# A change to a kernel

A Trainium2 kernel in Tile. Each change is traced through the code before it is run; then its result is given, and at the end why.

## The inputs

From the reference program:

~~~python
D_MODEL = 1024
BATCH = 1
SEQ = 256
DEPTH = 2
N_A_LAYERS = DEPTH // 2
N_B_LAYERS = DEPTH - N_A_LAYERS
HEAD_DIM = 64
SB_HEADS = D_MODEL // HEAD_DIM
SWA_Q_HEADS = D_MODEL // HEAD_DIM
SWA_KV_HEADS = 4
SWA_GROUP = SWA_Q_HEADS // SWA_KV_HEADS
WINDOW = 128
Q_BLOCK = 128
D_FF = 2816
ROPE_THETA = 10000.0
RMS_EPS = 1e-6
FFN_RES_SCALE = 0.5
kernel_name = "yoco_stickbreak_swa_sink_macaron"
_drawn_inputs = setup_inputs
def setup_inputs(seed: int = 0) -> dict:
    key = jax.random.key(seed)
    ks = jax.random.split(key, 20)
    f32 = jnp.float32
    def w(k, shape, fan_in):
        return jax.random.normal(k, shape, f32) * (fan_in ** -0.5)
    def gain(k, shape):
        return 1.0 + 0.02 * jax.random.normal(k, shape, f32)
    return {
        "x": jax.random.normal(ks[0], (BATCH, SEQ, D_MODEL), f32),
        "ffn1_norm": gain(ks[1], (DEPTH, D_MODEL)),
        "ffn1_w_in": w(ks[2], (DEPTH, D_MODEL, 2 * D_FF), D_MODEL),
        "ffn1_w_out": w(ks[3], (DEPTH, D_FF, D_MODEL), D_FF),
        "mix_norm": gain(ks[4], (DEPTH, D_MODEL)),
        "ffn2_norm": gain(ks[5], (DEPTH, D_MODEL)),
        "ffn2_w_in": w(ks[6], (DEPTH, D_MODEL, 2 * D_FF), D_MODEL),
        "ffn2_w_out": w(ks[7], (DEPTH, D_FF, D_MODEL), D_FF),
        "sb_w_qkv": w(ks[8], (N_A_LAYERS, D_MODEL, 3 * SB_HEADS * HEAD_DIM), D_MODEL),
        "sb_w_o": w(ks[9], (N_A_LAYERS, SB_HEADS * HEAD_DIM, D_MODEL), SB_HEADS * HEAD_DIM),
        "kv_norm": gain(ks[10], (D_MODEL,)),
        "kv_w": w(ks[11], (D_MODEL, 2 * SWA_KV_HEADS * HEAD_DIM), D_MODEL),
        "swa_w_q": w(ks[12], (N_B_LAYERS, D_MODEL, SWA_Q_HEADS * HEAD_DIM), D_MODEL),
        "swa_sinks": 0.5 * jax.random.normal(ks[13], (N_B_LAYERS, SWA_Q_HEADS), f32),
        "swa_w_o": w(ks[14], (N_B_LAYERS, SWA_Q_HEADS * HEAD_DIM, D_MODEL), SWA_Q_HEADS * HEAD_DIM),
        "final_norm": gain(ks[15], (D_MODEL,)),
    }
def setup_inputs(seed=0):
    import zlib
    import numpy as np
    out = dict(_drawn_inputs(seed))
    spreads = {}
    factors = {'ffn1_norm': 4.679,
     'mix_norm': 4.036,
     'ffn2_norm': 5.643,
     'kv_norm': 8.0,
     'swa_sinks': 31.089,
     'final_norm': 8.177}
    for name, (base, spread) in spreads.items():
        noise = np.random.default_rng([zlib.crc32(name.encode()), seed]).standard_normal(out[name].shape)
        drawn = base * np.exp(spread * noise) if base else spread * noise
        out[name] = __import__('jax').numpy.asarray(drawn.astype(out[name].dtype))
    for name, factor in factors.items():
        out[name] = (out[name] * factor).astype(out[name].dtype)
    return out
~~~

## The kernel

This version passes the check below.

~~~python
from contextlib import ExitStack
import concourse.bass as bass
import concourse.tile as tile
from concourse import bass_utils, mybir
from concourse.masks import make_identity
from concourse._compat import with_exitstack
F32 = mybir.dt.float32
F32R = mybir.dt.float32r
BF16 = mybir.dt.bfloat16
AF = mybir.ActivationFunctionType
ALU = mybir.AluOpType
AX = mybir.AxisListType
P = 128
D = 1024
KD = D // P
NT = 2
S = NT * P
DFF = 2816
KF = DFF // P
HD = 64
H = 16
KVH = 4
EPS = 1e-6
NEG = -1.0e30
Y_A = (3600, 3900, 3100)
Y_FREE = 900
Y_KV = 700
Y_UA = 4100
Y_UB = (4500, 4500)
Y_QK = 1000
G_TP = 3
Y_QT = (4000, 1200)
Y_KT = 3500
Y_O = 3700
Y_INTO = 2000
Y_B = (1700, 2300, 2200, 1500)
Y_ST = (3500, 1500, 700)
Y_SG = (700, 600)
Y_SQ0 = 300
Y_SQ = 1700
Y_POW = 500
Y_NAT = (3000, 2500)
PAIRS = 5
RAWS = 3
PIECE = 512
EVERY = 1000
SOLO = 0
TAIL = 4
ORDER_O = [((0, 1, 2, 3), (0, 1, 2, 3, 4, 5)), ((4, 5, 6, 7), (0, 1, 2, 3, 4, 5))]
ORDER_OB = [((0, 1, 2, 3), (0, 1, 2, 3, 4, 5)), ((4, 5, 6, 7), (0, 1, 2, 3, 4, 5))]
V1_AT = 3
HOLD = 0
TAIL_N = 8
N_KV = 1
ORDER_FFN = [(t, [k]) for k in range(KF - TAIL_N) for t in range(NT)] + [(t, list(range(KF - TAIL_N, KF))) for t in range(NT)]
@with_exitstack
def kernel_body(
    ctx: ExitStack,
    tc: tile.TileContext,
    x, ffn1_norm, ffn1_w_in, ffn1_w_out, mix_norm, ffn2_norm, ffn2_w_in, ffn2_w_out,
    sb_w_qkv, sb_w_o, kv_norm, kv_w, swa_w_q, swa_sinks, swa_w_o, final_norm,
    rope, out,
):
    nc = tc.nc
    PE, ACT, DVE, POOL = nc.tensor, nc.scalar, nc.vector, nc.gpsimd
    def sb(name, bufs, **kw):
        return ctx.enter_context(tc.tile_pool(name=name, bufs=bufs, **kw))
    ctx.enter_context(tc.manual_schedule(engines={getattr(mybir.EngineType, e) for e in ("PE", "Activation", "DVE", "Pool")}))
    const = sb("const", 1)
    hpool = sb("hpool", 1)
    npool = sb("npool", 2)
    xtp = sb("xtp", 1)
    rawp = sb("rawp", RAWS)
    pairp = sb("pairp", PAIRS)
    kvp = sb("kvp", 1)
    psum = sb("psum", 3, space=bass.MemoryType.PSUM)
    def bank(name):
        return psum.tile([P, 512], F32, name=name, tag="bank", bufs=6)
    def tp(name):
        return psum.tile([P, 512], F32, name=name, tag="tp", bufs=2)
    class Weave:
        def __init__(self):
            self.time, self.chains, self.inside, self.critical = 0.0, [], False, 0
        def spend(self, ns):
            self.time += ns
            if not self.inside:
                for c in list(self.chains):
                    while c in self.chains and c[0] <= self.time:
                        self.step(c)
                stream.pump()
        def step(self, c):
            was, self.inside = self.inside, True
            try:
                c[0] = self.time + next(c[1])
            except StopIteration:
                self.chains.remove(c)
            self.inside = was
        def start(self, gen):
            c = [self.time, gen]
            self.chains.append(c)
            self.step(c)
            return c
        def wait_for(self, cond):
            while not cond():
                c = min(self.chains, key=lambda c: c[0])
                self.time = max(self.time, c[0])
                self.step(c)
                if not self.inside:
                    stream.pump()
        def wait(self, *cs):
            self.wait_for(lambda: not any(c in self.chains for c in cs))
        def until(self, *cs):
            while any(c in self.chains for c in cs):
                yield 200
    class Stream:
        def __init__(self):
            self.plan, self.tiles = [], []
            self.loads, self.taken, self.free = 0, 0, [0.0] * PAIRS
            self.work, self.next, self.hold = None, 0.0, False
        def add(self, src, a, b, uses):
            self.plan.append((src, a, b, uses))
        def load(self, most=1000):
            while self.loads < most and self.loads < len(self.plan) and self.loads < len(self.tiles) + RAWS - (self.work is not None):
                src, a, b, uses = self.plan[self.loads]
                raw = None
                if src is not None:
                    raw = rawp.tile([P, a, b], F32, name="raw", tag="raw")
                    if self.loads == 1:
                        for i in range(0, a, 2):
                            nc.sync.dma_start(out=raw[:, i:i + 2], in_=src[:, i:i + 2])
                    elif self.loads:
                        nc.sync.dma_start(out=raw, in_=src)
                self.plan[self.loads] = (raw, a, b, uses)
                self.loads += 1
        def split(self, n):
            raw, a, b, uses = self.plan[n]
            hi = pairp.tile([P, a, b], F32R, name="w_hi", tag="hi")
            lo = pairp.tile([P, a, b], F32R, name="w_lo", tag="lo")
            self.tiles.append([hi, lo, uses])
            if raw is None:
                return
            r, h_, l_ = [w.rearrange("p a b -> p (a b)") for w in (raw, hi, lo)]
            prev = None
            if n == 0:
                for i in range(0, a * b, PIECE):
                    now = slice(i, i + PIECE)
                    ACT.copy(out=h_[:, now], in_=r[:, now])
                    POOL.tensor_sub(out=l_[:, now], in0=r[:, now], in1=h_[:, now].bitcast(F32))
                    yield
                return
            for i in range(0, a * b + PIECE, PIECE):
                if prev:
                    eng = POOL if i == PIECE and n >= SOLO and not weave.critical else DVE
                    eng.tensor_sub(out=l_[:, prev], in0=r[:, prev], in1=h_[:, prev].bitcast(F32))
                if i < a * b:
                    prev = slice(i, i + PIECE)
                    ACT.copy(out=h_[:, prev], in_=r[:, prev])
                    yield
        def piece(self, now=True):
            if self.work is None:
                if not self.free or len(self.tiles) == len(self.plan) or (not now and self.free[0] > weave.time):
                    return False
                self.free.pop(0)
                self.load()
                self.work = self.split(len(self.tiles))
            try:
                next(self.work)
            except StopIteration:
                self.work = None
                self.load()
            return True
        def pump(self):
            while not self.hold and self.next <= weave.time and self.piece(False):
                self.next = max(self.next, weave.time - 1500) + EVERY
            self.next = max(self.next, weave.time - 1500)
        def take(self):
            n = self.taken
            self.taken += 1
            while len(self.tiles) <= n or (len(self.tiles) == n + 1 and self.work is not None):
                assert self.piece(), "no room for the next weight tile"
            return self.tiles[n]
        def used(self, tile_):
            tile_[2] -= 1
            if tile_[2] == 0:
                self.free.append(weave.time + Y_FREE)
    weave, stream = Weave(), Stream()
    busy = [0]
    def room(n):
        return busy[0] + n <= 6
    def grab(n):
        while not room(n):
            yield 200
        busy[0] += n
    def mm(ps, lhsT, rhs, start, stop):
        PE.matmul(ps, lhsT=lhsT, rhs=rhs, start=start, stop=stop, skip_group_check=True)
    def cols(n, passes=1):
        weave.spend(passes * max(n, 256) / 2.4)
    hT = hpool.tile([P, KD, S], F32, name="hT")
    hN = hpool.tile([P, NT, D], F32, name="hN")
    grow = const.tile([64, P], F32, name="grow")
    gcol = const.tile([P, 64], F32, name="gcol")
    norms = [(ffn1_norm, 16), (mix_norm, 16), (ffn2_norm, 16), (kv_norm, 8)]
    def gain_rows(i):
        vec, n = norms[i]
        src = vec.rearrange("l (m p) -> (l m) p", p=P) if n == 16 else vec.rearrange("(m p) -> m p", p=P)
        nc.sync.dma_start(out=grow[16 * i:16 * i + n, :], in_=src)
    def gain(i, layer=0):
        return gcol[:, 16 * i + 8 * layer:16 * i + 8 * layer + 8]
    xs = x[0].rearrange("(t p) d -> p t d", p=P)
    def load_x(c):
        nc.sync.dma_start(out=hN[:, :, 256 * c:256 * c + 256], in_=xs[:, :, 256 * c:256 * c + 256])
    gain_rows(0)
    load_x(0)
    ident = const.tile([P, P], F32, name="ident")
    make_identity(nc, ident)
    identb = const.tile([P, P], BF16, name="identb")
    POOL.tensor_copy(out=identb, in_=ident)
    mhalf = const.tile([P, 1], F32, name="mhalf")
    POOL.memset(mhalf, -0.5)
    def triangle(name, base, sign, value, dt):
        f = const.tile([P, P], F32, name=name + "_f", tag="tri_f", bufs=2)
        POOL.memset(f, 0.0)
        POOL.affine_select(out=f, in_=f, compare_op=ALU.is_ge, fill=value, base=base,
                           pattern=[[-sign, P]], channel_multiplier=sign)
        m = const.tile([P, P], dt, name=name)
        POOL.tensor_copy(out=m, in_=f)
        return m
    mask_sb = triangle("mask_sb", -1, -1, NEG, BF16)
    mask_win = const.tile([P, S], F32, name="mask_win")
    POOL.memset(mask_win, 0.0)
    for i, (base, sign) in enumerate(((-1, -1), (0, 1))):
        POOL.affine_select(out=mask_win[:, i * P:(i + 1) * P], in_=mask_win[:, i * P:(i + 1) * P],
                           compare_op=ALU.is_ge, fill=NEG, base=base, pattern=[[-sign, P]],
                           channel_multiplier=sign)
    ntri = triangle("ntri", -1, -1, -1.0, F32R)
    onesf = const.tile([P, P], F32, name="onesf", tag="tri_f", bufs=2)
    POOL.memset(onesf, -1.0)
    ones = const.tile([P, P], F32, name="ones")
    POOL.memset(ones, 1.0)
    nones = const.tile([P, P], F32R, name="nones")
    POOL.tensor_copy(out=nones, in_=onesf)
    def half(j):
        return slice(j * 512, (j + 1) * 512)
    class Norm:
        def __init__(self, xT_, g):
            self.xh, self.xl = xT_
            self.g, self.made = g, [None] * KD
            self.acc = npool.tile([P, 2, S], F32, name="sq_acc", tag="sq_acc", bufs=1)
            self.rb = npool.tile([P, S], F32, name="rb", tag="rb")
            self.root = None
        def square(self, k):
            sq = self.acc if k == 0 else npool.tile([P, 2, S], F32, name="sq", tag="sq")
            ACT.activation(out=sq, in_=hT[:, k:k + 2], func=AF.Square, scale=1.0 / 32.0)
            if k:
                (DVE if k == KD - 2 else POOL).tensor_add(out=self.acc, in0=self.acc, in1=sq)
            if k == KD - 2:
                self.root = weave.start(self.roots())
        def roots(self):
            yield Y_ST[0]
            ps = bank("mean")
            for t in range(NT):
                for i in range(2):
                    mm(ps[:, t:t + 1], self.acc[:, i, t * P:(t + 1) * P], ones[:, 0:1], t + i == 0, i == 1)
            base = npool.tile([P, NT], F32, name="base", tag="base")
            DVE.tensor_scalar(out=base, in0=ps[:, 0:NT], scalar1=EPS, scalar2=None, op0=ALU.add)
            self.rs = npool.tile([P, NT], F32, name="rs", tag="rs")
            POOL.tensor_tensor(out=self.rs, in0=base, in1=mhalf.to_broadcast([P, NT]), op=ALU.pow)
            weave.critical = 0
            yield Y_ST[1]
            diag = npool.tile([P, S], F32, name="diag", tag="diag", bufs=1)
            for t in range(NT):
                ts_ = slice(t * P, (t + 1) * P)
                DVE.tensor_scalar(out=diag[:, ts_], in0=ident, scalar1=self.rs[:, t:t + 1], scalar2=None, op0=ALU.mult)
            yield Y_ST[2]
            ps = bank("root")
            for t in range(NT):
                ts_ = slice(t * P, (t + 1) * P)
                mm(ps[:, ts_], ones, diag[:, ts_], t == 0, t == 1)
            cols(S, 4)
            DVE.tensor_copy(out=self.rb, in_=ps[:, 0:S])
    def scaled_parts(xh, xl, g, k):
        ACT.mul(out=xh[:, k], in_=hT[:, k], mul=g[:, k:k + 1])
        DVE.scalar_tensor_tensor(out=xl[:, k], in0=hT[:, k], scalar=g[:, k:k + 1], in1=xh[:, k].bitcast(F32),
                                 op0=ALU.mult, op1=ALU.subtract)
    def split_to(hi, lo, src):
        ACT.copy(out=hi, in_=src)
        DVE.tensor_sub(out=lo, in0=src, in1=hi.bitcast(F32))
    def transposes(ps, srcs):
        for i, src in enumerate(srcs):
            PE.transpose(out=ps[:, i * P:(i + 1) * P], in_=src, identity=ident)
            cols(P)
    def quarters(ps):
        return ps.rearrange("p (a b) -> p a b", a=4)
    def mm3(ps, w, k, sl, xh, xl, first, last, stand):
        for i, (wp, xp) in enumerate(((w[0], xh), (w[1], xh), (w[0], xl))):
            pair = (wp[:, k, sl], xp) if stand else (xp, wp[:, k, sl])
            mm(ps, *pair, first and i == 0, last and i == 2)
        stream.used(w)
        cols(ps.shape[-1], 3)
    def new_xT(pool, name):
        return (pool.tile([P, KD, S], F32R, name=name + "_h", bufs=1),
                pool.tile([P, KD, S], F32R, name=name + "_l", bufs=1))
    def by_k(w):
        return w.rearrange("(k p) n -> p k n", p=P)
    every = slice(None)
    def dense512(ps, t, xT_, made, w):
        xh, xl = xT_
        ts_ = slice(t * P, (t + 1) * P)
        for k in range(KD):
            weave.wait(made[k])
            mm3(ps, w[k // 4], k % 4, every, xh[:, k, ts_], xl[:, k, ts_], k == 0, k == KD - 1, False)
    def dense_T(ps, pair, fs, norm, by_k=False):
        jk = [(j, k) for j in range(2) for k in range(KD)]
        for j, k in sorted(jk, key=lambda x: x[1]) if by_k else jk:
            weave.wait(norm.made[k])
            mm3(ps[:, j * S:(j + 1) * S], pair[j], k, fs, norm.xh[:, k], norm.xl[:, k],
                j == 0 and k == 0, k == KD - 1, True)
    def plan512(wv, c):
        for i in range(2):
            stream.add(wv[:, 4 * i:4 * i + 4, c:c + 512], 4, 512, 8)
    def plan256(wv, c):
        stream.add(wv[:, :, c:c + 256], KD, 256, 16)
    def plan_out(w, uses=16):
        wv = by_k(w)
        for k in range(0, wv.shape[1], 2):
            stream.add(wv[:, k:k + 2, :], 2, D, uses)
    def plan_ffn(w_in, w_out, then=None, uses=16):
        wv = by_k(w_in)
        for n, c in enumerate(range(0, DFF, 256)):
            if n == N_KV and then:
                then()
            plan256(wv, c)
            plan256(wv, DFF + c)
        plan_out(w_out, uses)
    def plan_all():
        plan_ffn(ffn1_w_in[0], ffn1_w_out[0])
        wv = by_k(sb_w_qkv[0])
        plan512(wv, 2 * D)
        for g in range(4):
            if g == V1_AT:
                plan512(wv, 2 * D + 512)
            plan256(wv, 256 * g)
            plan256(wv, D + 256 * g)
        if V1_AT == 4:
            plan512(wv, 2 * D + 512)
        plan_out(sb_w_o[0])
        plan_ffn(ffn2_w_in[0], ffn2_w_out[0])
        stream.add(None, KD, S, 2 * KD)
        plan_ffn(ffn1_w_in[1], ffn1_w_out[1], lambda: plan512(by_k(kv_w), 0))
        plan512(by_k(swa_w_q[0]), 0)
        plan512(by_k(swa_w_q[0]), 512)
        plan_out(swa_w_o[0])
        plan_ffn(ffn2_w_in[1], ffn2_w_out[1], uses=8)
    def out_proj(ah, al, nk, scale, norm, order, ready):
        acc, wt = {}, {}
        def mms(k, m):
            if k not in wt:
                wt[k] = wt[k + 1] = stream.take()
            weave.wait(*ready(k))
            if m // 2 not in acc:
                weave.wait_for(lambda: room(1))
                busy[0] += 1
                acc[m // 2] = bank(f"acc{m // 2}")
            mm3(acc[m // 2][:, m % 2 * S:(m % 2 + 1) * S], wt[k], k % 2, slice(m * P, (m + 1) * P),
                ah[:, k], al[:, k], k == 0 and m % 2 == 0, k == nk - 1, True)
        def finish(i):
            ms = slice(2 * i, 2 * i + 2)
            DVE.scalar_tensor_tensor(out=hT[:, ms], in0=two(acc[i]), scalar=scale, in1=hT[:, ms],
                                     op0=ALU.mult, op1=ALU.add)
            busy[0] -= 1
            weave.critical = 1
            for m in (2 * i, 2 * i + 1):
                scaled_parts(norm.xh, norm.xl, norm.g, m)
            norm.square(2 * i)
            return
            yield
        for ms, ks in order:
            for k in ks:
                for m in ms:
                    mms(k, m)
        stream.next += HOLD
        for i in range(KD // 2):
            for k in range(ks[-1] + 1, nk):
                for m in (2 * i, 2 * i + 1):
                    mms(k, m)
            norm.made[2 * i] = norm.made[2 * i + 1] = weave.start(finish(i))
        return norm
    def out_last(ah, al, scale, g):
        acc, done = [None, None], [[], []]
        wt = {}
        hg = [hT.rearrange("p k s -> p (k s)")[:, t * D:(t + 1) * D] for t in range(NT)]
        def mms(t, k, halves=(0, 1)):
            if k not in wt:
                wt[k] = wt[k + 1] = stream.take()
            if acc[t] is None:
                acc[t] = [bank(f"acc{t}{j}") for j in range(2)]
            ts_ = slice(t * P, (t + 1) * P)
            for j in halves:
                mm3(acc[t][j], wt[k], k % 2, half(j), ah[:, k, ts_], al[:, k, ts_], k == 0, k == KF - 1, False)
        def finish(t):
            ssq = npool.tile([P, 2], F32, name="ssq", tag="ssq")
            for j in range(2):
                while j not in done[t]:
                    yield 50
                hs = hN[:, t, half(j)]
                DVE.scalar_tensor_tensor(out=hs, in0=acc[t][j], scalar=scale, in1=hs, op0=ALU.mult, op1=ALU.add)
                sq = npool.tile([P, 512], BF16, name="sq_n", tag="sq")
                ACT.activation(out=sq, in_=hs, func=AF.Square, scale=1.0 / 32.0, accum_out=ssq[:, j:j + 1])
                DVE.tensor_mul(out=hg[t][:, half(j)], in0=hs, in1=g[:, half(j)])
                weave.critical = 1
            yield Y_SQ
            base = npool.tile([P, 1], F32, name="base", tag="base1")
            DVE.scalar_tensor_tensor(out=base, in0=ssq[:, 0:1], scalar=EPS, in1=ssq[:, 1:2],
                                     op0=ALU.add, op1=ALU.add)
            rstd = npool.tile([P, 1], F32, name="rstd", tag="rstd")
            POOL.tensor_tensor(out=rstd, in0=base, in1=mhalf, op=ALU.pow)
            weave.critical = 0
            yield Y_POW
            for j in range(2):
                hs = hg[t][:, half(j)]
                if j == 0:
                    DVE.tensor_scalar(out=hs, in0=hs, scalar1=rstd, scalar2=None, op0=ALU.mult)
                else:
                    ACT.mul(out=hs, in_=hs, mul=rstd)
                nc.sync.dma_start(out=out[0, t * P:(t + 1) * P, half(j)], in_=hs)
        chains = []
        for t, ks in ORDER_FFN:
            last = ks[-1] == KF - 1
            for k in ks[:-2] if last else ks:
                mms(t, k)
            if last:
                for j in range(2):
                    for k in ks[-2:]:
                        mms(t, k, (j,))
                    done[t].append(j)
                    if j == 0:
                        chains.append(weave.start(finish(t)))
        return chains
    def ffn(pool, norm, then=None, first=None):
        hh = pool.tile([P, KF, S], F32R, name="aT_h")
        hl = pool.tile([P, KF, S], F32R, name="aT_l")
        def act_T(f, ps):
            yield from weave.until(norm.root)
            sg = pool.tile([P, 2 * S], F32, name="sg", tag="sg", bufs=2)
            DVE.tensor_mul(out=two(sg), in0=two(ps), in1=norm.rb.unsqueeze(1).to_broadcast([P, 2, S]))
            ACT.activation(out=sg[:, 0:S], in_=sg[:, 0:S], func=AF.Silu)
            yield Y_SG[0]
            POOL.tensor_mul(out=sg[:, 0:S], in0=sg[:, 0:S], in1=sg[:, S:2 * S])
            yield Y_SG[1]
            split_to(hh[:, f], hl[:, f], sg[:, 0:S])
            yield 700
        for n in range(KF // 2):
            if n == N_KV and then:
                then()
            ps = [None, None]
            if n or first is None:
                pair = [stream.take(), stream.take()]
            else:
                ps = [bank("gu_ps") for _ in range(2)]
                pair = []
                for j in range(2):
                    for k in range(KD):
                        if j == 0:
                            first(k)
                        if k == 0:
                            pair.append(stream.tiles[0] if j == 0 else stream.take())
                        for b in range(2):
                            mm3(ps[b][:, j * S:(j + 1) * S], pair[j], k, slice(b * P, (b + 1) * P), norm.xh[:, k],
                                norm.xl[:, k], j == 0 and k == 0, k == KD - 1, True)
            for b in range(2):
                if ps[b] is None:
                    ps[b] = tp("gu_ps")
                    dense_T(ps[b], pair, slice(b * P, (b + 1) * P), norm, n + b == 0)
                c = weave.start(act_T(2 * n + b, ps[b]))
        return hh, hl, lambda k: [c] if k == KF - 1 else []
    xT = new_xT(xtp, "xT")
    def av(ops, par, w, v):
        rs = slice(par * HD, (par + 1) * HD)
        for i in range(2):
            vs = v(i)
            mm(ops[rs, i * S:(i + 1) * S], vs[0], w[:, i * S:(i + 1) * S], i == 0, False)
            mm(ops[rs, i * S + P:(i + 1) * S], vs[1], w[:, 512 + i * P:512 + (i + 1) * P], False, i == 1)
            cols(384, 4)
    def two(ap):
        return ap.rearrange("p (i q) -> p i q", i=2)
    def twice(m):
        return m.unsqueeze(1).to_broadcast([P, 2, P])
    def stick_breaking(pool, oh, ol, norm):
        v = [hN[:, t] for t in range(NT)]
        table = []
        def value(j, t, ps):
            yield from weave.until(norm.root)
            ACT.mul(out=v[t][:, 512 * j:512 * (j + 1)], in_=ps, mul=norm.rs[:, t:t + 1])
            have.append(j)
        def values(j):
            w = [stream.take(), stream.take()]
            for t in range(NT):
                ps = bank("v_ps") if j == 0 else tp("v_ps")
                dense512(ps, t, xT, norm.made, w)
                weave.start(value(j, t, ps))
        ops = [None] * 4
        have = []
        def heads(g, par, qT, kT):
            n = 2 * g + par
            if n >= 2:
                yield from weave.until(chains[n - 2])
            rs = slice(par * HD, (par + 1) * HD)
            yield from grab(2)
            z0, z1 = bank("z0"), bank("z1")
            for i in range(2):
                mm(z0[:, i * S:(i + 1) * S], kT[rs, i, 0:P], qT[rs, i, :], i == 0, False)
            for i in range(2):
                mm(z1[:, i * P:(i + 1) * P], kT[rs, i, P:S], qT[rs, i, P:S], i == 0, False)
            mm(two(z0)[:, :, 0:P], identb, twice(mask_sb), False, False)
            mm(two(z1[:, 0:S]), identb, twice(mask_sb), False, True)
            cols(768, 4)
            cols(512)
            e = pool.tile([P, 768], F32, name="e")
            if not table:
                table.append(ACT.preload_act_table_set("natural_log_exp_and_others"))
            parts = ((z0, e[:, 0:512]), (z1[:, 0:S], e[:, 512:768]))
            for zp, ep in parts:
                ACT.activation(out=ep, in_=zp, func=AF.Abs)
            ACT.activation(out=e, in_=e, func=AF.Exp, scale=-1.0)
            ACT.activation(out=e, in_=e, func=AF.Ln, bias=1.0)
            yield Y_A[0]
            for zp, ep in parts:
                DVE.scalar_tensor_tensor(out=ep, in0=zp, scalar=0.0, in1=ep, op0=ALU.max, op1=ALU.add)
            sh = pool.tile([P, 768], F32R, name="sp_h")
            sl = pool.tile([P, 768], F32R, name="sp_l")
            DVE.tensor_copy(out=sh, in_=e)
            DVE.tensor_sub(out=sl, in0=e, in1=sh.bitcast(F32))
            yield Y_A[1]
            for s_ in (sh, sl):
                mm(z0, ntri, s_[:, 0:512], False, False)
                mm(two(z0)[:, :, P:S], nones, two(s_[:, 512:768]), False, s_ is sl)
                mm(z1[:, 0:S], ntri, s_[:, 512:768], False, s_ is sl)
                cols(1024)
            for zp, ep in parts:
                ACT.activation(out=ep, in_=zp, func=AF.Exp)
            busy[0] -= 2
            yield Y_A[2]
            while len(have) < 2 * (g // 2 + 1):
                yield 200
            if par == 0:
                if g < 3:
                    yield from grab(1)
                ops[g] = (bank if g < 3 else tp)("o_ps")
            else:
                yield from weave.until(chains[n - 1])
            av(ops[g], par, e, lambda i: [v[t][:, (4 * g + 2 * i + par) * HD:(4 * g + 2 * i + par + 1) * HD]
                                          for t in range(NT)])
            if par == 1:
                split_to(oh[:, 2 * g:2 * g + 2], ol[:, 2 * g:2 * g + 2], two(ops[g]))
                busy[0] -= g < 3
                yield Y_O
        chains = []
        values(0)
        for g in range(4):
            if g == V1_AT:
                values(1)
            pair = (stream.take(), stream.take())
            qT = pool.tile([P, 2, S], F32, name="qT")
            kT = pool.tile([P, 2, S], F32, name="kT")
            for b in range(2):
                ps = tp("qk_ps")
                dense_T(ps, pair, slice(b * P, (b + 1) * P), norm)
                weave.wait(norm.root)
                DVE.scalar_tensor_tensor(out=qT[:, b], in0=ps[:, 0:S], scalar=0.125, in1=norm.rb,
                                         op0=ALU.mult, op1=ALU.mult)
                DVE.tensor_mul(out=kT[:, b], in0=ps[:, S:2 * S], in1=norm.rb)
            for par in range(2):
                chains.append(None)
                chains[-1] = weave.start(delayed(Y_QK + Y_UA * par, heads(g, par, qT, kT)))
        if V1_AT == 4:
            values(1)
        return chains
    def delayed(ns, gen):
        yield ns
        yield from gen
    def rotary(dst, tmp, src, t, table, nh):
        cos = rp[:, t, table].unsqueeze(1).to_broadcast([P, nh, HD])
        sin = rp[:, t, table + 1].unsqueeze(1).to_broadcast([P, nh, HD])
        DVE.tensor_mul(out=tmp[:, :, 0:32], in0=src[:, :, 32:64], in1=sin[:, :, 0:32])
        DVE.tensor_mul(out=tmp[:, :, 32:64], in0=src[:, :, 0:32], in1=sin[:, :, 32:64])
        DVE.tensor_mul(out=dst, in0=src, in1=cos)
        DVE.tensor_add(out=dst, in0=dst, in1=tmp)
    kT_s = kvp.tile([P, KVH, S], F32, name="kT_s")
    v_s = kvp.tile([P, NT, KVH * HD], F32, name="v_s")
    def shared_kv(g, norm):
        xkv = stream.take()
        def into():
            yield Y_INTO
            for k in range(KD):
                scaled_parts(*xkv[0:2], g, k)
                yield Y_KV
        def keys(t, ps):
            yield from weave.until(norm.root)
            rs = norm.rs[:, t:t + 1]
            ACT.mul(out=v_s[:, t], in_=ps[:, 256:512], mul=rs)
            room = hN[:, t]
            kr = room[:, 0:512].rearrange("p (n a d) -> p n a d", n=KVH, a=2)
            tmp, k_ = [room[:, c:c + 256].rearrange("p (n d) -> p n d", n=KVH) for c in (512, 768)]
            ACT.mul(out=room[:, 768:1024], in_=ps[:, 0:256], mul=rs)
            yield 700
            rotary(kr[:, :, 0, :], tmp, k_, t, 0, KVH)
            DVE.tensor_copy(out=kr[:, :, 1, :], in_=kr[:, :, 0, :])
            yield Y_KT
            tps = tp("kT_ps")
            transposes(tps, [kr[:, g].rearrange("p a d -> p (a d)") for g in range(KVH)])
            ACT.copy(out=kT_s[:, :, t * P:(t + 1) * P], in_=quarters(tps))
        mine = weave.start(into())
        def products():
            w = [stream.take(), stream.take()]
            weave.wait(mine)
            for t in range(NT):
                ps = tp("kv_ps")
                dense512(ps, t, xkv[0:2], norm.made, w)
                for _ in range(KD):
                    stream.used(xkv)
                weave.start(keys(t, ps))
        return products
    def sliding_window(pool, oh, ol, norm):
        qT = pool.tile([P, KD, S], F32, name="qT_s", bufs=1)
        def queries(j, t, ps):
            qr = pool.tile([P, 8, HD], F32, name="qr")
            tmp = pool.tile([P, 8, HD], F32, name="qr_t", bufs=1)
            q_ = pool.tile([P, 8, HD], F32, name="q_", bufs=1)
            yield from weave.until(norm.root)
            ACT.mul(out=q_.rearrange("p n d -> p (n d)"), in_=ps, mul=norm.rs[:, t:t + 1])
            rotary(qr, tmp, q_, t, 2, 8)
            yield Y_QT[0]
            tps = tp("qT_ps")
            transposes(tps, [qr[:, 2 * i:2 * i + 2].rearrange("p a d -> p (a d)") for i in range(4)])
            ACT.copy(out=qT[:, 4 * j:4 * j + 4, t * P:(t + 1) * P], in_=quarters(tps))
            yield Y_QT[1]
        ops = [None] * 4
        pts = {}
        def heads(g, par, qs):
            n = 2 * g + par
            yield from weave.until(*qs)
            while n >= 3 and n - 3 not in pts:
                yield 200
            rs = slice(par * HD, (par + 1) * HD)
            yield from grab(2)
            z0, z1 = bank("zs0"), bank("zs1")
            for i in range(2):
                mm(z0[:, i * S:(i + 1) * S], qT[rs, 2 * g + i, P:S], kT_s[rs, g, :], i == 0, False)
            for i in range(2):
                mm(z1[:, i * P:(i + 1) * P], qT[rs, 2 * g + i, 0:P], kT_s[rs, g, 0:P], i == 0, False)
            cols(768, 4)
            heads_ = [4 * g + 2 * i + par for i in range(2)]
            m = pool.tile([P, 4], F32, name="m", bufs=4)
            e = pool.tile([P, 768], F32, name="es_p", bufs=3)
            views = [(i, z0[:, i * S:(i + 1) * S], e[:, i * S:(i + 1) * S], mask_win) for i in range(2)]
            views += [(2 + i, z1[:, i * P:(i + 1) * P], e[:, 512 + i * P:512 + (i + 1) * P], mask_win[:, P:S])
                      for i in range(2)]
            for i, src, dst, mask in views:
                DVE.tensor_tensor_reduce(out=dst, in0=src, in1=mask, scale=1.0,
                                         scalar=sinks[:, heads_[i % 2]:heads_[i % 2] + 1],
                                         op0=ALU.add, op1=ALU.max, accum_out=m[:, i:i + 1])
            busy[0] -= 2
            nm = pool.tile([P, 4], F32, name="nm", bufs=4)
            DVE.tensor_scalar(out=nm, in0=m, scalar1=-1.0, scalar2=None, op0=ALU.mult)
            es = pool.tile([P, 4], F32, name="es", bufs=4)
            sk = sinks[:, heads_[0]:heads_[1] + 1:2].unsqueeze(1).to_broadcast([P, 2, 2])
            DVE.tensor_tensor(out=two(es), in0=sk, in1=two(m), op=ALU.subtract)
            yield Y_B[0]
            sm = pool.tile([P, 4], F32, name="sm", bufs=4)
            for i, src, dst, mask in views:
                ACT.activation(out=dst, in_=dst, func=AF.Exp, bias=nm[:, i:i + 1], accum_out=sm[:, i:i + 1])
            ACT.activation(out=es, in_=es, func=AF.Exp)
            yield Y_B[1]
            DVE.tensor_add(out=sm, in0=sm, in1=es)
            DVE.reciprocal(out=sm, in_=sm)
            for i, src, dst, mask in views:
                DVE.tensor_scalar(out=dst, in0=dst, scalar1=sm[:, i:i + 1], scalar2=None, op0=ALU.mult)
            yield Y_B[2]
            yield from grab(2)
            pt = [bank(f"pt{i}") for i in range(2)]
            for i in range(2):
                q0 = slice(512 + i * P, 512 + (i + 1) * P)
                k0, k1 = slice(i * S, i * S + P), slice(i * S + P, (i + 1) * S)
                PE.transpose(out=pt[0][:, k0], in_=e[:, q0], identity=ident)
                PE.transpose(out=pt[0][:, k1], in_=e[:, k0], identity=ident)
                PE.transpose(out=pt[1][:, i * P:(i + 1) * P], in_=e[:, k1], identity=ident)
                cols(768)
            w = pool.tile([P, 768], F32, name="ws")
            ACT.copy(out=w[:, 0:512], in_=pt[0])
            DVE.tensor_copy(out=w[:, 512:768], in_=pt[1][:, 0:S])
            busy[0] -= 2
            pts[n] = True
            yield Y_B[3]
            if par == 0:
                if g < G_TP:
                    yield from grab(1)
                ops[g] = (bank if g < G_TP else tp)("os_ps")
            else:
                yield from weave.until(chains[n - 1])
            av(ops[g], par, w, lambda i: [v_s[:, t, g * HD:(g + 1) * HD] for t in range(NT)])
            if par == 1:
                split_to(oh[:, 2 * g:2 * g + 2], ol[:, 2 * g:2 * g + 2], two(ops[g]))
                busy[0] -= g < G_TP
                yield Y_O
        qs = {}
        chains = []
        for j in range(2):
            w = [stream.take(), stream.take()]
            for t in range(NT):
                ps = bank("q_ps") if j == 0 else tp("q_ps")
                dense512(ps, t, xT, norm.made, w)
                qs[j, t] = weave.start(queries(j, t, ps))
            for n in range(4 * j, 4 * j + 4):
                chains.append(None)
                chains[-1] = weave.start(delayed(Y_UB[j] * (n % 4), heads(n // 2, n % 2, (qs[j, 0], qs[j, 1]))))
        return chains
    def phase(fn, bufs=2):
        with tc.tile_pool(name="phase", bufs=bufs, reuse_waits="tile") as pool:
            return fn(pool)
    def one(pool, name):
        return pool.tile([P, KD, S], F32R, name=name, bufs=1)
    plan_all()
    stream.load(1)
    w0 = by_k(ffn1_w_in[0])
    for c in range(4):
        if c:
            load_x(c)
        nc.sync.dma_start(out=stream.plan[0][0][:, 2 * c:2 * c + 2], in_=w0[:, 2 * c:2 * c + 2, 0:256])
    stream.load()
    def gains(n):
        ps = tp("gain_ps")
        PE.transpose(out=ps[:, 0:n], in_=grow[0:n, :], identity=ident[0:n, 0:n])
        DVE.tensor_copy(out=gcol[:, 0:n], in_=ps[:, 0:n])
    norm = Norm(xT, gain(0))
    begun = []
    def begin(k):
        c = (k + 1) // 2
        if c in begun or c == 4:
            return
        begun.append(c)
        stream.piece()
        ps = tp("x_ps")
        ks = (2 * c, 2 * c + 1)
        transposes(ps, [hN[:, t, k * P:(k + 1) * P] for k in ks for t in range(NT)])
        if c == 0:
            gains(16)
        DVE.tensor_copy(out=hT[:, 2 * c:2 * c + 2], in_=two(ps))
        for k in ks:
            scaled_parts(norm.xh, norm.xl, norm.g, k)
            norm.made[k] = None
        if c == 3:
            stream.taken = 1
            stream.hold = False
            weave.start(squares())
    def squares():
        for k in range(0, KD, 2):
            yield Y_SQ0
            norm.square(k)
    stream.hold = True
    sinks = const.tile([P, H], F32, name="sinks")
    rp = const.tile([P, NT, 4, HD], F32, name="rp")
    for i in range(1, 4):
        gain_rows(i)
    nc.sync.dma_start(out=sinks, in_=swa_sinks[0].unsqueeze(0).to_broadcast([P, H]))
    nc.sync.dma_start(out=rp, in_=rope.rearrange("(t p) c d -> p t c d", p=P))
    def ffn_phase(norm, g, then=None, first=None):
        def run(pool):
            hh, hl, ready = ffn(pool, norm, then, first)
            if first:
                gains(56)
            return out_proj(hh, hl, KF, 0.5, Norm(xT, g), [(range(KD), range(KF - TAIL))], ready)
        return phase(run, 1)
    def mix_phase(norm, mix, g, order):
        def run(pool):
            oh, ol = one(pool, "o_h"), one(pool, "o_l")
            chains = mix(pool, oh, ol, norm)
            return out_proj(oh, ol, KD, 1.0, Norm(xT, g), order, lambda k: chains[2 * (k // 2):2 * (k // 2) + 2])
        return phase(run)
    norm = ffn_phase(norm, gain(1), first=begin)
    norm = mix_phase(norm, stick_breaking, gain(2), ORDER_O)
    norm = ffn_phase(norm, gain(0, 1))
    norm = ffn_phase(norm, gain(1, 1), then=shared_kv(gain(3), norm))
    norm = mix_phase(norm, sliding_window, gain(2, 1), ORDER_OB)
    def last_phase(pool):
        g_fin = kT_s.rearrange("p g s -> p (g s)")
        nc.sync.dma_start(out=g_fin, in_=final_norm.unsqueeze(0).to_broadcast([P, D]))
        def natural():
            yield Y_NAT[0]
            for t in range(NT):
                for j in range(2):
                    ps = bank("h_ps")
                    transposes(ps, [hT[:, k, t * P:(t + 1) * P] for k in range(4 * j, 4 * j + 4)])
                    ACT.copy(out=hN[:, t, half(j)], in_=ps)
                    yield Y_NAT[1]
        def begin_natural():
            nat.append(weave.start(natural()))
        nat = []
        hh, hl, ready = ffn(pool, norm, begin_natural)
        weave.wait(*nat, *ready(KF - 1))
        weave.wait(*out_last(hh, hl, 0.5, g_fin))
    phase(last_phase, 1)
_INS = ['x', 'ffn1_norm', 'ffn1_w_in', 'ffn1_w_out', 'mix_norm', 'ffn2_norm', 'ffn2_w_in', 'ffn2_w_out',
        'sb_w_qkv', 'sb_w_o', 'kv_norm', 'kv_w', 'swa_w_q', 'swa_sinks', 'swa_w_o', 'final_norm']
_OUTS = [((1, S, D), 'float32')]
def _rope():
    import numpy as np
    half = HD // 2
    inv = (10000.0 ** (-np.arange(half, dtype=np.float64) / half)).astype(np.float32)
    ang = (np.arange(S, dtype=np.float32)[:, None] * inv[None, :]).astype(np.float64)
    cos = np.concatenate([np.cos(ang)] * 2, axis=1)
    sin = np.concatenate([-np.sin(ang), np.sin(ang)], axis=1)
    return np.ascontiguousarray(np.stack([cos, sin, cos / 8, sin / 8], axis=1).astype(np.float32))
def kernel(**inputs):
    import numpy as _np
    import concourse.bacc as _bacc
    import concourse.tile as _tile
    from concourse import mybir as _mybir
    from concourse.bass_utils import run_bass_kernel_spmd as _run
    nc = _bacc.Bacc("TRN2", target_bir_lowering=False, num_devices=1)
    arrays, args = {}, []
    given = [(name, inputs[name]) for name in _INS] + [("rope", _rope())]
    for name, a in given:
        a = _np.ascontiguousarray(a)
        arrays[f"in_{name}_dram"] = a
        args.append(nc.dram_tensor(f"in_{name}_dram", a.shape, _mybir.dt.from_np(a.dtype), kind="ExternalInput").ap())
    for i, (shape, dtype) in enumerate(_OUTS):
        dt = _mybir.dt.from_np(_np.dtype(dtype))
        args.append(nc.dram_tensor(f"out_{i}_dram", shape, dt, kind="ExternalOutput").ap())
    with _tile.TileContext(nc, schedule_with_timeline_sim=True) as tc:
        kernel_body(tc, *args)
    r = _run(nc, [arrays], core_ids=[0])
    return r.results[0]["out_0_dram"]
~~~

## The check

Each version is built for the chip and then run in the instruction-level simulator with its race detector on. The run must end, and the outputs must be finite and agree with the reference within bounds. A version can fail by a data race, a semaphore race, a deadlock, NaN or inf, wrong values, a read of memory that it has not written, or a refusal by the build. The simulator fills memory that was never written with NaN and refuses most reads of bytes that still belong to an earlier tile. Tile gives a tile its slot at its first write; tiles of one tag take their slots in the order in which the code first writes them, while other ready work may be reordered; a deadlock over slots is found when the kernel is built.

## Change 1, to the kernel above

~~~diff
--- before.py
+++ after.py
@@ -34,7 +34,7 @@
 Y_O = 3700
 Y_INTO = 2000
 Y_B = (1700, 2300, 2200, 1500)
-Y_ST = (3500, 1500, 700)
+Y_ST = (5000, 1500, 700)
 Y_SG = (700, 600)
 Y_SQ0 = 300
 Y_SQ = 1700
@@ -50,6 +50,8 @@
 ORDER_OB = [((0, 1, 2, 3), (0, 1, 2, 3, 4, 5)), ((4, 5, 6, 7), (0, 1, 2, 3, 4, 5))]
 V1_AT = 3
 HOLD = 0
+WARM = 10
+WARM2 = 4
 TAIL_N = 8
 N_KV = 1
 ORDER_FFN = [(t, [k]) for k in range(KF - TAIL_N) for t in range(NT)] + [(t, list(range(KF - TAIL_N, KF))) for t in range(NT)]
@@ -142,8 +144,8 @@
             r, h_, l_ = [w.rearrange("p a b -> p (a b)") for w in (raw, hi, lo)]
             prev = None
             if n == 0:
-                for i in range(0, a * b, PIECE):
-                    now = slice(i, i + PIECE)
+                for i in range(0, a * b, b):
+                    now = slice(i, i + b)
                     ACT.copy(out=h_[:, now], in_=r[:, now])
                     POOL.tensor_sub(out=l_[:, now], in0=r[:, now], in1=h_[:, now].bitcast(F32))
                     yield
@@ -209,36 +211,46 @@
     xs = x[0].rearrange("(t p) d -> p t d", p=P)
     def load_x(c):
         nc.sync.dma_start(out=hN[:, :, 256 * c:256 * c + 256], in_=xs[:, :, 256 * c:256 * c + 256])
-    gain_rows(0)
-    load_x(0)
+    for c in range(2):
+        nc.sync.dma_start(out=hN[:, :, c * P:(c + 1) * P], in_=xs[:, :, c * P:(c + 1) * P])
+        if c == 0:
+            gain_rows(0)
+    warm = const.tile([P, 1], BF16, name="warm")
+    DVE.memset(warm, 1.0)
+    ACT.preload_act_table_set("silu_and_others")
+    def warm_up(n):
+        ps = bank("warm_ps")
+        for i in range(n):
+            mm(ps[:, 0:S], warm.to_broadcast([P, P]), warm.to_broadcast([P, S]), i == 0, i == n - 1)
+    warm_up(WARM)
     ident = const.tile([P, P], F32, name="ident")
     make_identity(nc, ident)
     identb = const.tile([P, P], BF16, name="identb")
-    POOL.tensor_copy(out=identb, in_=ident)
+    DVE.tensor_copy(out=identb, in_=ident)
     mhalf = const.tile([P, 1], F32, name="mhalf")
-    POOL.memset(mhalf, -0.5)
+    DVE.memset(mhalf, -0.5)
     def triangle(name, base, sign, value, dt):
         f = const.tile([P, P], F32, name=name + "_f", tag="tri_f", bufs=2)
-        POOL.memset(f, 0.0)
+        DVE.memset(f, 0.0)
         POOL.affine_select(out=f, in_=f, compare_op=ALU.is_ge, fill=value, base=base,
                            pattern=[[-sign, P]], channel_multiplier=sign)
         m = const.tile([P, P], dt, name=name)
-        POOL.tensor_copy(out=m, in_=f)
+        DVE.tensor_copy(out=m, in_=f)
         return m
     mask_sb = triangle("mask_sb", -1, -1, NEG, BF16)
     mask_win = const.tile([P, S], F32, name="mask_win")
-    POOL.memset(mask_win, 0.0)
+    DVE.memset(mask_win, 0.0)
     for i, (base, sign) in enumerate(((-1, -1), (0, 1))):
         POOL.affine_select(out=mask_win[:, i * P:(i + 1) * P], in_=mask_win[:, i * P:(i + 1) * P],
                            compare_op=ALU.is_ge, fill=NEG, base=base, pattern=[[-sign, P]],
                            channel_multiplier=sign)
     ntri = triangle("ntri", -1, -1, -1.0, F32R)
     onesf = const.tile([P, P], F32, name="onesf", tag="tri_f", bufs=2)
-    POOL.memset(onesf, -1.0)
+    DVE.memset(onesf, -1.0)
     ones = const.tile([P, P], F32, name="ones")
-    POOL.memset(ones, 1.0)
+    DVE.memset(ones, 1.0)
     nones = const.tile([P, P], F32R, name="nones")
-    POOL.tensor_copy(out=nones, in_=onesf)
+    DVE.tensor_copy(out=nones, in_=onesf)
     def half(j):
         return slice(j * 512, (j + 1) * 512)
     class Norm:
@@ -439,8 +451,9 @@
     def ffn(pool, norm, then=None, first=None):
         hh = pool.tile([P, KF, S], F32R, name="aT_h")
         hl = pool.tile([P, KF, S], F32R, name="aT_l")
+        acts = []
         def act_T(f, ps):
-            yield from weave.until(norm.root)
+            yield from weave.until(norm.root, *acts[:f - 1])
             sg = pool.tile([P, 2 * S], F32, name="sg", tag="sg", bufs=2)
             DVE.tensor_mul(out=two(sg), in0=two(ps), in1=norm.rb.unsqueeze(1).to_broadcast([P, 2, S]))
             ACT.activation(out=sg[:, 0:S], in_=sg[:, 0:S], func=AF.Silu)
@@ -458,21 +471,19 @@
             else:
                 ps = [bank("gu_ps") for _ in range(2)]
                 pair = []
-                for j in range(2):
-                    for k in range(KD):
-                        if j == 0:
-                            first(k)
-                        if k == 0:
-                            pair.append(stream.tiles[0] if j == 0 else stream.take())
-                        for b in range(2):
-                            mm3(ps[b][:, j * S:(j + 1) * S], pair[j], k, slice(b * P, (b + 1) * P), norm.xh[:, k],
-                                norm.xl[:, k], j == 0 and k == 0, k == KD - 1, True)
+                first(ps, pair)
+                pair.append(stream.take())
+                for k in range(KD):
+                    for b in range(2):
+                        mm3(ps[b][:, S:2 * S], pair[1], k, slice(b * P, (b + 1) * P), norm.xh[:, k],
+                            norm.xl[:, k], False, k == KD - 1, True)
             for b in range(2):
                 if ps[b] is None:
                     ps[b] = tp("gu_ps")
                     dense_T(ps[b], pair, slice(b * P, (b + 1) * P), norm, n + b == 0)
-                c = weave.start(act_T(2 * n + b, ps[b]))
-        return hh, hl, lambda k: [c] if k == KF - 1 else []
+                acts.append(None)
+                acts[-1] = weave.start(act_T(2 * n + b, ps[b]))
+        return hh, hl, lambda k: [acts[k]]
     xT = new_xT(xtp, "xT")
     def av(ops, par, w, v):
         rs = slice(par * HD, (par + 1) * HD)
@@ -487,7 +498,7 @@
         return m.unsqueeze(1).to_broadcast([P, 2, P])
     def stick_breaking(pool, oh, ol, norm):
         v = [hN[:, t] for t in range(NT)]
-        table = []
+        ACT.preload_act_table_set("natural_log_exp_and_others")
         def value(j, t, ps):
             yield from weave.until(norm.root)
             ACT.mul(out=v[t][:, 512 * j:512 * (j + 1)], in_=ps, mul=norm.rs[:, t:t + 1])
@@ -516,8 +527,6 @@
             cols(768, 4)
             cols(512)
             e = pool.tile([P, 768], F32, name="e")
-            if not table:
-                table.append(ACT.preload_act_table_set("natural_log_exp_and_others"))
             parts = ((z0, e[:, 0:512]), (z1[:, 0:S], e[:, 512:768]))
             for zp, ep in parts:
                 ACT.activation(out=ep, in_=zp, func=AF.Abs)
@@ -538,6 +547,8 @@
                 cols(1024)
             for zp, ep in parts:
                 ACT.activation(out=ep, in_=zp, func=AF.Exp)
+            if n == 7:
+                ACT.preload_act_table_set("silu_and_others")
             busy[0] -= 2
             yield Y_A[2]
             while len(have) < 2 * (g // 2 + 1):
@@ -622,6 +633,7 @@
         return products
     def sliding_window(pool, oh, ol, norm):
         qT = pool.tile([P, KD, S], F32, name="qT_s", bufs=1)
+        ACT.preload_act_table_set("natural_log_exp_and_others")
         def queries(j, t, ps):
             qr = pool.tile([P, 8, HD], F32, name="qr")
             tmp = pool.tile([P, 8, HD], F32, name="qr_t", bufs=1)
@@ -670,6 +682,8 @@
             for i, src, dst, mask in views:
                 ACT.activation(out=dst, in_=dst, func=AF.Exp, bias=nm[:, i:i + 1], accum_out=sm[:, i:i + 1])
             ACT.activation(out=es, in_=es, func=AF.Exp)
+            if n == 7:
+                ACT.preload_act_table_set("silu_and_others")
             yield Y_B[1]
             DVE.tensor_add(out=sm, in0=sm, in1=es)
             DVE.reciprocal(out=sm, in_=sm)
@@ -725,33 +739,50 @@
     for c in range(4):
         if c:
             load_x(c)
-        nc.sync.dma_start(out=stream.plan[0][0][:, 2 * c:2 * c + 2], in_=w0[:, 2 * c:2 * c + 2, 0:256])
+        for ks in (slice(2 * c, 2 * c + 2),) if c else (slice(0, 1), slice(1, 2)):
+            nc.sync.dma_start(out=stream.plan[0][0][:, ks], in_=w0[:, ks, 0:256])
     stream.load()
     def gains(n):
         ps = tp("gain_ps")
         PE.transpose(out=ps[:, 0:n], in_=grow[0:n, :], identity=ident[0:n, 0:n])
         DVE.tensor_copy(out=gcol[:, 0:n], in_=ps[:, 0:n])
     norm = Norm(xT, gain(0))
-    begun = []
     def begin(k):
-        c = (k + 1) // 2
-        if c in begun or c == 4:
-            return
-        begun.append(c)
+        ps = xps.pop(k)
+        DVE.tensor_copy(out=hT[:, k], in_=ps[:, 0:S])
+        ACT.mul(out=norm.xh[:, k], in_=hT[:, k], mul=norm.g[:, k:k + 1])
         stream.piece()
-        ps = tp("x_ps")
-        ks = (2 * c, 2 * c + 1)
-        transposes(ps, [hN[:, t, k * P:(k + 1) * P] for k in ks for t in range(NT)])
-        if c == 0:
-            gains(16)
-        DVE.tensor_copy(out=hT[:, 2 * c:2 * c + 2], in_=two(ps))
-        for k in ks:
-            scaled_parts(norm.xh, norm.xl, norm.g, k)
-            norm.made[k] = None
-        if c == 3:
-            stream.taken = 1
-            stream.hold = False
-            weave.start(squares())
+        DVE.scalar_tensor_tensor(out=norm.xl[:, k], in0=hT[:, k], scalar=norm.g[:, k:k + 1],
+                                 in1=norm.xh[:, k].bitcast(F32), op0=ALU.mult, op1=ALU.subtract)
+    xps = {}
+    def turn(k):
+        xps[k] = (tp if k % 2 else bank)("x_ps")
+        transposes(xps[k], [hN[:, t, k * P:(k + 1) * P] for t in range(NT)])
+    def first_products(ps, pair):
+        for k in range(KD):
+            if k == 0:
+                gains(16)
+                turn(0)
+                turn(1)
+                begin(0)
+                warm_up(WARM2)
+            if k + 1 < KD:
+                begin(k + 1)
+            if k == 0:
+                pair.append(stream.tiles[0])
+            wh, wl = pair[0][0:2]
+            for w, xp in ((wh, norm.xh), (wh, norm.xl), (wl, norm.xh)):
+                for b in range(2):
+                    mm(ps[b][:, 0:S], w[:, k, b * P:(b + 1) * P], xp[:, k], k == 0 and w is wh and xp is norm.xh,
+                       k == KD - 1 and w is wl)
+            cols(S, 6)
+            if k + 2 < KD:
+                turn(k + 2)
+        for _ in range(2 * KD):
+            stream.used(pair[0])
+        stream.taken = 1
+        stream.hold = False
+        weave.start(squares())
     def squares():
         for k in range(0, KD, 2):
             yield Y_SQ0
@@ -776,7 +807,7 @@
             chains = mix(pool, oh, ol, norm)
             return out_proj(oh, ol, KD, 1.0, Norm(xT, g), order, lambda k: chains[2 * (k // 2):2 * (k // 2) + 2])
         return phase(run)
-    norm = ffn_phase(norm, gain(1), first=begin)
+    norm = ffn_phase(norm, gain(1), first=first_products)
     norm = mix_phase(norm, stick_breaking, gain(2), ORDER_O)
     norm = ffn_phase(norm, gain(0, 1))
     norm = ffn_phase(norm, gain(1, 1), then=shared_kv(gain(3), norm))
~~~

### Trace

1. The diff in order.
   - `Y_ST[0]` goes from 3500 to 5000. `WARM` and `WARM2` are added.
   - `split(0)` steps by `b` = 256 instead of 512.
   - The first x chunk is loaded as two 128-column DMAs. `warm` (bf16 [P,1]), a table preload and `warm_up` (tag `bank`) are added. Constant memsets and copies move from Pool to DVE.
   - `act_T` waits for earlier acts, and `ready` returns `[acts[k]]`.
   - The first FFN products move into `first_products`, `turn` and `begin` (tags `bank` and `tp`).
   - Table preloads are placed at the phase edges. The first weight DMA is split.

2. Input coverage. The two new DMAs write `hN` columns 0:128 and 128:256. The later loop `if c: load_x(c)` writes 256:1024. For c = 0 the raw weight gets `slice(0, 1)` and `slice(1, 2)`, then 2:4, 4:6 and 6:8. Every k of `raw` and every column of `hN` is written before use.

3. Warm-up operands. `DVE.memset(warm, 1.0)` fills all 128 rows of the single column. `warm.to_broadcast([P, P])` is a step-0 read within that column with one partition step in dim 0. Both operands are bf16 and the output is 256 fp32 columns, half a bank. The Trainium skill, TensorE page, gives the step range of fast weight load as -1023 to 1024, so 0 lies inside it. `warm_ps` is never read, so only PE holds it. `mm` is defined above the call.

4. Constants. Does `tri_f` with two slots lock? The writers are `mask_sb_f`, `ntri_f`, then `onesf`. `onesf` needs the first slot, whose last reader is the DVE copy to `mask_sb`, earlier on the same queue. DVE waits on Pool for `affine_select`, and Pool waits only on earlier DVE memsets, so there is no cycle. The dtypes are fp32, bf16 and F32R in SBUF, all legal for DVE.

5. Splitting weight 0. A 2048-element row in steps of 256 gives 8 pieces, piece k being exactly `[:, k]`. `begin(0)` to `begin(7)` call `stream.piece()` eight times, and `hold` is True, so `pump` adds none. In trip k = 0, `begin(0)` and `begin(1)` precede the products. In trip 3, `begin(4)` precedes products 3, whose piece came in trip 2. In trip 7 no begin is due, and piece 7 came in trip 6. The generator is suspended after its eighth yield; `take()` with `taken = 1` finishes it, then runs `split(1)` to the end. Hi and lo exist before every read.

6. Use counts. `plan256` gives 16 uses. The new code calls `used` 2·8 = 16 times on tile 0, and the second half calls `mm3` 16 times on `pair[1]`. Each frees once.

7. Accumulation flags. For each `ps[b]`, start is true only at k = 0 with `wh` and `xh`. The Trainium skill, PSUM page, says this clears the bits of the whole bank. The half S:2S then begins with start False after the first half is complete, finds clear bits and overwrites. The two b groups lie in different banks. The three products are wh·xh, wh·xl and wl·xh, the same set as before.

8. Slots in the start. Tag `bank` is first written in this order: warm, x0, warm again, gu0, gu1, x2, x4, x6. Could x4 or x6 wait on gu? The warm slots free on PE alone, and x0 frees after the DVE copy in `begin(0)`. At most gu0, gu1 and one or two x tiles are live out of 6, and slots come from the free pool. Tag `tp` carries gain, x1, x3, x5, x7; `turn(3)` follows `begin(1)`, and each copy out is issued before the slot is needed again. `turn(k+2)` follows `begin(k+1)` throughout, and `xps.pop(k)` always finds its entry.

9. Gains. `gains(16)` is issued before `begin(0)` reads `norm.g`. Its DVE copy precedes the ACT read, which Tile orders. Rows 16:56 are used only by `gains(56)`.

10. Does the longer `Y_ST` move the root product behind a PE write that waits on it? In the first FFN `squares` starts at t = 0 and the fourth square falls at about 1280. Roots step at about 6400, 8000 and 8960. The j = 1 products end at 5120, and f = 2 and f = 3 (tag `tp`) fill 5120 to 15360. The f = 4 write needs the `act_T(2)` multiply, due near 11500, so it is already issued. In the later FFNs f = 0 and f = 1 take `tp` until about 10670 after root start. The root is issued at about 8200 and the multiplies by about 8800. The margin is thinner but positive. In `values(0)`, the two `v_ps` plus mean and root are 4 banks of 6.

11. Act chaining. `acts.append(None)` precedes `weave.start`. For f = 0, `acts[:-1]` of `[None]` is empty; for f = 1, `acts[:0]` is empty; for f = 2 it holds act 0; for f = 21 it holds 0 to 19. A chain waits only on lower numbers, so no circle forms, and `None` is never in `chains`. With `sg` at 2 slots, the order now matches the slots. One act lasts about 2600 against 5120 per f, so no backlog arises. `ready(k)` indexes 0..21 of 22 entries. In `out_last` the wait is on act 21; act 20 started 5120 earlier and is complete.

12. With shared kv, `kv_ps` first needs `tp` at about 10670, the same point as f = 2 in step 10, and its keys wait on a root already issued. `kT_ps` follows at about 19600 with the `kv0` slot free.

13. Table preloads. Could an Exp run under the silu set? The preload sits after the Exps of n = 7. Head 6 starts 4100 or 4500 earlier, so its Exps are ahead. The Trainium skill, ScalarE page, adds that the compiler back end puts a load before every activation that needs one. Squares and copies are filler functions. Whether the builder knows the name `silu_and_others` is not shown; the passing kernel already uses this call with another set name.

14. Weighing. No step ends in a fault. The riskiest access is the `tp` write of f = 2 in a later FFN behind the delayed root. It is closed by the root product and `act_T` multiplies being issued near 8800, ahead of the write at about 10670. The remaining doubt is the preload set name and the broadcast stationary operand. The forecast is a pass.

Verdict before the run: it passes the check (chance of passing: 86 in 100).

### Result

The version passed the check.

## Why change 1 passed

A near version deadlocked:

~~~text
DeadlockException: Deadlock detected!
Tile sg_478 (needed by I-479, InstTensorTensor from kernel.py::431) is waiting for a slot of tag 'sg' (without tag= or offset=, a tile's tag is its name) of pool 'phase' (bufs=2); all of that tag's slots are held by sg_453, sg_456.
Tile raw_538 (needed by I-539, InstDMACopy from kernel.py::134) is waiting for a slot of tag 'raw' (without tag= or offset=, a tile's tag is its name) of pool 'rawp' (bufs=3); all of that tag's slots are held by raw_358, raw_391, raw_468.
Tile gu_ps_552 (needed by I-553, InstMatmult from kernel.py::197) is waiting for a slot of tag 'tp' of pool 'psum' (bufs=2); all of that tag's slots are held by gu_ps_393, gu_ps_481.
[cut]
~~~

From that version to this one (the hunks that bear on the fault; 2 others are left out):

~~~diff
--- before.py
+++ after.py
@@ -426,6 +452,7 @@
         hh = pool.tile([P, KF, S], F32R, name="aT_h")
         hl = pool.tile([P, KF, S], F32R, name="aT_l")
+        acts = []
         def act_T(f, ps):
-            yield from weave.until(norm.root)
+            yield from weave.until(norm.root, *acts[:f - 1])
             sg = pool.tile([P, 2 * S], F32, name="sg", tag="sg", bufs=2)
             DVE.tensor_mul(out=two(sg), in0=two(ps), in1=norm.rb.unsqueeze(1).to_broadcast([P, 2, S]))
@@ -455,6 +482,7 @@
                     ps[b] = tp("gu_ps")
                     dense_T(ps[b], pair, slice(b * P, (b + 1) * P), norm, n + b == 0)
-                c = weave.start(act_T(2 * n + b, ps[b]))
-        return hh, hl, lambda k: [c] if k == KF - 1 else []
+                acts.append(None)
+                acts[-1] = weave.start(act_T(2 * n + b, ps[b]))
+        return hh, hl, lambda k: [acts[k]]
     xT = new_xT(xtp, "xT")
     def av(ops, par, w, v):
~~~

The place most likely to break is tag `sg` with `bufs=2`. Under `manual_schedule` each listed engine keeps the issued order. A third `sg` is first written by a DVE `tensor_mul`, while the first tile is released only after its `split_to`, whose `tensor_sub` is also on DVE. If the third multiply is issued first, it blocks the instruction that would free its slot.

With `Y_ST[0]` = 5000 this occurs in the first FFN. Counting from `weave.start(squares())`, the root ends near 9390 and releases acts 0 and 1 together. Their split follows near 10990, while the products of f = 2 finish near 10670, so act 2 would multiply first. With 3500 in this schedule the split would fall near 9390, before act 2 multiplies. The unchained passing kernel has 3500 and also starts `squares` earlier, inside `begin` while the j = 0 products are still being issued, so its split comes earlier still relative to f = 2.

`weave.until(norm.root, *acts[:f - 1])` holds act f until acts 0 to f-2 have ended, so at most two tiles are open in issue order. The near version lacks it: `sg_478` waits with `sg_453` and `sg_456` holding both slots. That these are acts 2, 0 and 1 is likely. The `raw` and `gu_ps` waits are likely consequences. The single-queue rule comes from the code and message; the times are hand counts.

The trace in hindsight. Step 11 decided it, noting that the chain makes "the order" match the `sg` slots, but it undervalued the line.
Step 11 is false in "5120 per f, so no backlog arises". Acts 0 and 1 both wait for the root until about 9390, and act 2 starts near 10670, before an unchained split near 10990. Only the chain prevents the lock.
Step 10 is false in "the multiplies by about 8800". In a later FFN act 1 starts only near 10670, so only act 0 can multiply by then; its conclusion stands.
Step 14 is false in naming the `tp` write as the riskiest access; `sg` was.
Step 13 guessed that "Squares" are filler. The result settles that the build accepts the `silu_and_others` preload and the broadcast operand; the chip is not run.

To carry over. When a delay such as `Y_ST[0]` grows in a hand-ordered kernel, count how many waiting generators are released together and compare the third `sg` write with the first tile's last reader on the same queue. Average spacing does not bound the tiles open at once; a wait such as `acts[:f - 1]` does.
